# A change to a kernel

A Trainium2 kernel in Tile. Each change is traced through the code before it is run; then its result is given, and at the end why.

## The inputs

From the reference program:

~~~python
D_MODEL = 1024
BATCH = 1
SEQ = 1024
DEPTH = 1
DEC_BATCH = 8
DEC_SEQ = 1
PAST_LEN = 8192
PAGE_SIZE = 128
A_HEADS = 4
A_DK = 128
A_DV = 128
A_KWIDTH = A_HEADS * A_DK
A_WIDTH = A_HEADS * A_DV
CONV_WIDTH = 4
CONV_CH = 2 * A_KWIDTH + A_WIDTH
DELTA_CHUNK = 64
B_GROUPS = 4
B_WIDTH = D_MODEL // 2
B_CHUNK = 128
MEM_LEN = 256
C_HEADS = 4
C_DH = 128
C_WIDTH = C_HEADS * C_DH
N_BRANCH = 3
EPS = 1e-6
SPLIT_SIZES = (A_KWIDTH, A_KWIDTH, A_WIDTH, A_HEADS, A_HEADS, A_WIDTH,
               B_WIDTH, B_WIDTH, B_WIDTH, C_WIDTH, C_WIDTH, N_BRANCH * D_MODEL)
IN_COLS = sum(SPLIT_SIZES)
kernel_name = "hybrid_delta_chunkmlp_memxattn_step"
_first_inputs = setup_inputs
_narrow_inputs = setup_inputs
~~~

The reference program's inputs, by name, type and shape:

~~~text
x_prompt: float32 [1, 1024, 1024]
x_sample: float32 [8, 1, 1024]
cache_mem_k: float32 [1, 8, 256, 4, 128]
cache_mem_v: float32 [1, 8, 256, 4, 128]
state_delta: float32 [1, 8, 4, 128, 128]
state_conv: float32 [1, 8, 3, 1536]
mem_prompt: float32 [1, 256, 1024]
norm_g: float32 [1, 1024]
w_in: float32 [1, 1024, 7688]
conv_w: float32 [1, 4, 1536]
a_log: float32 [1, 4]
dt_bias: float32 [1, 4]
a_norm_g: float32 [1, 128]
ln_v_g: float32 [1, 512]
ln_v_b: float32 [1, 512]
w_spatial: float32 [1, 4, 128, 128]
b_spatial: float32 [1, 4, 128]
mem_norm_g: float32 [1, 1024]
w_mem_kv: float32 [1, 1024, 1024]
w_br_a: float32 [1, 512, 1024]
w_br_b: float32 [1, 512, 1024]
w_br_c: float32 [1, 512, 1024]
b_gate: float32 [1, 3, 1024]
w_out: float32 [1, 1024, 1024]
final_norm_g: float32 [1024]
~~~

## The kernel

This version passes the check below. Parts that the changes do not touch are left out, as marked.

~~~python
from contextlib import ExitStack
import numpy as np
import concourse.bass as bass
import concourse.bacc as bacc
import concourse.tile as tile
from concourse import mybir
from concourse._compat import with_exitstack
from concourse.bass_utils import run_bass_kernel_spmd
from concourse.masks import make_identity
F32 = mybir.dt.float32
F32R = mybir.dt.float32r
I32 = mybir.dt.int32
# ... lines 13 to 16 left out
DRAM = bass.MemoryType.DRAM
P = 128
D = 1024
T = 1024
NB = 8
NT = T + NB
KT = D // P
NW = 344
NS = 3
H = 4
CC = 8
MEM = 256
EPS = 1e-6
DKS = 128 ** -0.5
NEG = -1.0e30
O_Q, O_K, O_V, O_AB, O_AG = 0, 512, 1024, 1536, 1544
O_BU, O_BV, O_BG, O_CQ, O_CG, O_MG = 2056, 2568, 3080, 3592, 4104, 4616
# ... lines 34 to 82 left out
class Streams:
    def __init__(self):
        self.items = []
    def add(self, gen):
        self.items.append([gen, 0])
# ... lines 88 to 96 left out
    def until(self, cond):
        while not cond():
            assert self.items
            self.tick()
@with_exitstack
def tile_mixer_step(ctx: ExitStack, tc: tile.TileContext, a):
    nc = tc.nc
    V, S, G, PE, SP = nc.vector, nc.scalar, nc.gpsimd, nc.tensor, nc.sync
    ctx.enter_context(tc.manual_schedule())
    run = Streams()
    tick = run.tick
    done = set()
    def pool(name, bufs=1, **kw):
        return tc.tile_pool(name=name, bufs=bufs, **kw)
    def scoped(st, name, bufs=1, side="left"):
        return st.enter_context(pool(name, bufs, side=side, reuse_waits="tile"))
    const = ctx.enter_context(pool("const"))
    hst = ExitStack()
    big = scoped(hst, "big", side="right")
    wp = ctx.enter_context(pool("wp", 2))
    sm = ctx.enter_context(pool("sm", 2))
    dr = ctx.enter_context(pool("dr", 1, space=DRAM))
# ... lines 119 to 121 left out
    def tp():
        return ps.tile([P, 512], F32, tag="tp", name="tp", bufs=2)
    def dl():
        return ps.tile([P, 512], F32, tag="dl", name="dl", bufs=4)
    def f32(ap):
        return ap.bitcast(F32)
    def split(hi, lo, src):
        S.copy(out=hi, in_=src)
        V.tensor_tensor(out=lo, in0=src, in1=f32(hi), op=ALU.subtract)
    def rsqrt_ops(out, x, tag):
# ... lines 132 to 136 left out
        for _ in range(3):
            yield V.tensor_tensor(out=t, in0=out, in1=out, op=ALU.mult)
            yield V.scalar_tensor_tensor(out=t, in0=t, scalar=0.5, in1=x, op0=ALU.mult, op1=ALU.mult)
            yield V.scalar_tensor_tensor(
                out=out, in0=t, scalar=1.5, in1=out, op0=ALU.subtract, op1=ALU.mult, reverse0=True
            )
    def rsqrt(out, x, tag):
        for _ in rsqrt_ops(out, x, tag):
            pass
    def rsqrt_slow(out, x, tag, per=4):
        for i, _ in enumerate(rsqrt_ops(out, x, tag)):
            if i % per == per - 1:
                yield
# ... lines 150 to 153 left out
    colv = const.tile([P, 89], F32, name="colv")
    c_bg, c_cw, c_an = 16, 40, 88
    hTh = big.tile([P, KT, NT], F32R, name="hTh")
    hTl = big.tile([P, KT, NT], F32R, name="hTl")
    def transpose(out, in_):
        p = in_.shape[0]
        PE.transpose(out, in_, ident[:p, :p])
# ... lines 161 to 184 stand in the diff
            nk = order[i][3]
            raws[i] = wp.tile([P, KT, P], F32, tag="raw", name="raw", bufs=3)[:, :nk]
            S.dma_start(out=raws[i], in_=order[i][2])
    def w_split(i, slow=True):
        if i < len(order) and i not in splits:
            nk = order[i][3]
            hi = wp.tile([P, KT, P], F32R, tag="whi", name="whi")[:, :nk]
            lo = wp.tile([P, KT, P], F32R, tag="wlo", name="wlo")[:, :nk]
            splits[i] = (hi, lo)
            S.copy(out=hi, in_=raws[i])
# ... lines 195 to 209 stand in the diff
    def mm3(out, wh, wl, rh, rl, nk, ticks=True, ks=None):
        ks = list(range(nk)) if ks is None else ks
        for k in ks:
            for i, (w, r) in enumerate(((wh, rh), (wh, rl), (wl, rh))):
                PE.matmul(out, lhsT=w(k), rhs=r(k), start=(k == 0 and i == 0), stop=(k == nk - 1 and i == 2))
            if ticks and k % 2 == 1:
                tick()
    def h_group(w, n):
        sl = slice(n * NW, (n + 1) * NW)
# ... lines 219 to 226 stand in the diff
        n_t = len(srcs)
        ss = np_.tile([P, n_t], F32, tag="nss", name="nss")
        r = np_.tile([P, n_t], F32, tag="nrs", name="nrs")
        xs = []
        V.memset(ss, 1.0)
        for i, src in enumerate(srcs):
            n = src.shape[0]
            if loaded is None:
                x = np_.tile([P, D], F32, tag="x", name="x")[:n]
# ... lines 236 to 238 left out
            xn = np_.tile([P, D], F32, tag="xn", name="xn", bufs=2)[:n]
            S.activation(out=xn, in_=x, func=AF.Square, accum_out=ss[:n, i:i + 1])
            xs.append((x, n))
            yield
        V.tensor_scalar(out=ss, in0=ss, scalar1=1.0 / D, scalar2=EPS, op0=ALU.mult, op1=ALU.add)
        yield from rsqrt_slow(r, ss, tag, 1)
        for i, (x, n) in enumerate(xs):
            xn = np_.tile([P, D], F32, tag="xn", name="xn", bufs=2)[:n]
# ... lines 247 to 250 left out
            for b in range(2):
# ... lines 252 to 255 left out
                cs = slice(c0 + i * P, c0 + i * P + n)
# ... lines 257 to 266 left out
        SP.dma_start(out=x[:srcs[i].shape[0]], in_=srcs[i])
# ... lines 268 to 270 left out
    SP.dma_start(out=ng_bc, in_=a["norm_g"].partition_broadcast(P))
# ... lines 272 to 277 left out
    SP.dma_start(out=vrow[0:8], in_=a["norm_g"].rearrange("(k p) -> k p", p=P))
    SP.dma_start(out=vrow[8:16], in_=a["mem_norm_g"].rearrange("(k p) -> k p", p=P))
    SP.dma_start(out=vrow[16:40], in_=a["b_gate"].rearrange("b (k p) -> (b k) p", p=P))
    SP.dma_start(out=vrow[40:88], in_=a["conv_w"].rearrange("j (k p) -> (j k) p", p=P))
    SP.dma_start(out=vrow[88:89], in_=a["a_norm_g"].unsqueeze(0))
    scr = np_.tile([24, 1536], F32, name="scr", bufs=1)
    SP.dma_start(out=scr, in_=a["state_conv"].rearrange("b j c -> (b j) c"))
# ... lines 285 to 291 left out
        V.tensor_copy(out=colv, in_=t[:, :89])
# ... lines 293 to 296 left out
        V.tensor_copy(out=scT, in_=t[:, :288].rearrange("p (i n) -> p i n", i=12))
# ... lines 298 to 309 left out
    for _ in n_a:
        pass
    for i in range(2):
        for _ in w_split(i, slow=False):
# ... lines 314 to 318 left out
    ya_d, bv_d, ug_d, yc_d, yb_d = (
        [dr.tile([P, NT], F32, name=f"{n}{h}") for h in range(H)] for n in ("ya", "bv", "ug", "yc", "yb")
    )
    gate_d = {}
    def stage():
        return wp.tile([P, NT], F32, tag="stg", name="stg", bufs=3)
    def bc4(x):
        return x.unsqueeze(2).to_broadcast([P, x.shape[1], P])
# ... lines 327 to 329 left out
    def conv_gen(ti, dstk, raw, key):
# ... lines 331 to 333 left out
        S.copy(out=crow, in_=t[:11, :P])
        cs = slice(ti * P, (ti + 1) * P)
        SP.dma_start(out=a["sc_prompt"][:, cs], in_=crow[0:3])
        SP.dma_start(out=a["sc_sample"][:, 2, cs], in_=crow[3:11])
# ... lines 338 to 341 left out
        V.tensor_scalar(out=d, in0=raw[:, 0:T], scalar1=cw[0], scalar2=None, op0=ALU.mult)
        V.tensor_scalar(out=e, in0=s[:, 0], scalar1=cw[0], scalar2=None, op0=ALU.mult)
# ... lines 344 to 349 left out
        S.activation(out=dstk, in_=dstk, func=AF.Silu)
        done.add(key)
    def qkv_tile(name, h):
        if name == "k":
            kq_t[h] = xp.tile([P, 2, NT], F32, tag="kq", name="kq")
            v_t[h] = xp.tile([P, NT], F32, tag="vt", name="vt")
        ti, dstk = {
            "k": (4 + h, kq_t[h][:, 0]),
            "v": (8 + h, v_t[h]),
            "q": (h, kq_t[h][:, 1]),
        }[name]
        raw = xp.tile([P, 3 + NT], F32, tag="xraw", name="xraw", bufs=2)
        G.memset(raw[:, 0:3], 0.0)
        def evac(n, sl, o):
            S.copy(out=raw[:, 3 + n * NW:3 + (n + 1) * NW], in_=o)
            if n == NS - 1:
                run.add(conv_gen(ti, dstk, raw, (name, h)))
        return evac
    e_k, e_v = qkv_tile("k", 0), qkv_tile("v", 0)
    w_pos[0] = 2
    w2 = [splits.pop(0), splits.pop(1)]
    for n in range(NS):
        last = ("na", 2), ("nb", 2), ("ncc", 2)
        run.until(lambda: last[n] in done)
# ... lines 374 to 380 stand in the diff
    G.affine_select(
        out=mask, in_=mask, pattern=[[1, P]], compare_op=ALU.is_ge, fill=NEG, base=0, channel_multiplier=-1
    )
    ut = dp.tile([P, P], F32, name="ut")
# ... lines 385 to 388 left out
    SP.dma_start(out=al_bc[:, 0], in_=a["a_log"].partition_broadcast(P))
    SP.dma_start(out=al_bc[:, 1], in_=a["dt_bias"].partition_broadcast(P))
# ... lines 391 to 394 left out
    wab = dp.tile([P, KT, 8], F32, name="wab")
    SP.dma_start(out=wab, in_=w_in_v[:, :, O_AB:O_AB + 8])
    wab2 = dp.tile([P, KT, 16], F32R, name="wab2")
    split(wab2[:, :, 0:8], wab2[:, :, 8:16], wab)
    ab = dp.tile([16, 9 * P], F32, tag="r", name="ab")
    G.memset(ab[:, NT:], 0.0)
    beta = dp.tile([P, H, 9], F32, name="beta")
# ... lines 402 to 405 left out
    ekd = dp.tile([P, H, CC], F32, name="ekd")
# ... lines 407 to 409 left out
    for n in range(NS):
        sl = slice(n * NW, (n + 1) * NW)
# ... lines 412 to 417 left out
        S.copy(out=ab[:, sl], in_=o)
    def gates_gen():
        sel = dp.tile([16, 8], F32, name="sel")
        V.tensor_tensor(out=sel, in0=ident[:16, 0:8], in1=ident[:16, 8:16], op=ALU.add)
# ... lines 422 to 426 left out
        V.tensor_copy(out=abt, in_=t[:, :72].rearrange("p (i t h) -> p t h i", i=9, t=2))
        yield
        S.activation(out=beta, in_=abt[:, 0], func=AF.Exp, scale=-1.0)
        z = abt[:, 1]
        V.tensor_tensor(out=z, in0=z, in1=al_bc[:, 1].unsqueeze(2).to_broadcast([P, H, 9]), op=ALU.add)
        e1 = dp.tile([P, H, 9], F32, name="e1")
        V.tensor_scalar(out=e1, in0=z, scalar1=-1.0, scalar2=None, op0=ALU.mult)
        V.tensor_tensor(out=e1, in0=z, in1=e1, op=ALU.min)
        S.activation(out=e1, in_=e1, func=AF.Exp)
        S.activation(out=al_bc[:, 0], in_=al_bc[:, 0], func=AF.Exp)
        yield
        V.tensor_scalar(out=beta, in0=beta, scalar1=1.0, scalar2=None, op0=ALU.add)
        V.reciprocal(out=beta, in_=beta)
        s1 = dp.tile([P, H, 9], F32, name="s1")
        V.tensor_scalar(out=s1, in0=e1, scalar1=2.0, scalar2=None, op0=ALU.add)
        V.reciprocal(out=s1, in_=s1)
        V.tensor_tensor(out=s1, in0=s1, in1=e1, op=ALU.mult)
        s2 = dp.tile([P, H, 9], F32, name="s2")
        V.tensor_tensor(out=s2, in0=s1, in1=s1, op=ALU.mult)
        V.tensor_scalar(out=e1, in0=s2, scalar1=2.0 / 17.0, scalar2=None, op0=ALU.mult)
# ... lines 447 to 451 left out
        V.scalar_tensor_tensor(out=e1, in0=e1, scalar=2.0, in1=s1, op0=ALU.add, op1=ALU.mult)
        V.scalar_tensor_tensor(out=z, in0=z, scalar=0.0, in1=e1, op0=ALU.max, op1=ALU.add)
# ... lines 454 to 457 left out
        V.tensor_copy(out=gp, in_=g[:, :, :CC])
# ... lines 459 to 465 left out
        S.copy(out=gcr, in_=t[:32, 128:256])
        SP.dma_start(out=gcd, in_=gcr)
        sbg = dr.tile([NB, 2, H], F32, name="sbg")
        SP.dma_start(out=sbg[:, 0], in_=beta[:NB, :, 8])
        SP.dma_start(out=sbg[:, 1], in_=g[:NB, :, 8])
        tg = t[:, 32:64].rearrange("p (h c) -> p h c", h=H)
        V.tensor_copy(out=gc, in_=t[:, 0:32].rearrange("p (h c) -> p h c", h=H))
        V.tensor_tensor(out=ekd, in0=tg, in1=gc, op=ALU.subtract)
        S.activation(out=egl, in_=tg, func=AF.Exp)
        S.activation(out=eg, in_=gc, func=AF.Exp)
        S.activation(out=ekd, in_=ekd, func=AF.Exp)
        sbb = dp.tile([P, NB, 2, H], F32, name="sbb")
        SP.dma_start(out=sbb, in_=sbg.rearrange("b t h -> (b t h)").partition_broadcast(P))
        done.add("gates")
        yield 5
        V.tensor_copy(out=bs, in_=sbb[:, :, 0].rearrange("p b h -> p h b"))
        S.activation(out=as_, in_=sbb[:, :, 1].rearrange("p b h -> p h b"), func=AF.Exp)
        done.add("sgates")
    ag_t = {}
    def sample_gen(h):
        kq, vs = kq_s[h]
        ks, qs = kq[:, 0], kq[:, 1]
        st = dp.tile([P, NB, P], F32, tag="st", name="st")
        SP.dma_start(out=st, in_=a["state_delta"][:, h].rearrange("b k v -> k b v"))
        pr = sm.tile([P, 3, NB], F32, tag="pr", name="pr")
        V.tensor_tensor(out=pr[:, 0], in0=ks, in1=ks, op=ALU.mult)
        V.tensor_tensor(out=pr[:, 1], in0=qs, in1=qs, op=ALU.mult)
        V.tensor_tensor(out=pr[:, 2], in0=ks, in1=qs, op=ALU.mult)
# ... lines 494 to 497 left out
        V.tensor_scalar(out=ssn, in0=t[:, 0:24], scalar1=EPS, scalar2=None, op0=ALU.add)
        kqd = sm.tile([P, NB], F32, tag="kqd", name="kqd")
        V.tensor_copy(out=kqd, in_=t[:, 16:24])
# ... lines 501 to 503 left out
        V.tensor_scalar(out=rn[:, 8:16], in0=rn[:, 8:16], scalar1=DKS, scalar2=None, op0=ALU.mult)
        kqn = sm.tile([P, 2, NB], F32, tag="kqn", name="kqn")
        V.tensor_tensor(out=kqn, in0=kq, in1=rn.rearrange("p (t b) -> p t b", t=2), op=ALU.mult)
        V.tensor_tensor(out=kqd, in0=kqd, in1=rn[:, 0:8], op=ALU.mult)
        V.tensor_tensor(out=kqd, in0=kqd, in1=rn[:, 8:16], op=ALU.mult)
# ... lines 509 to 515 left out
        V.tensor_tensor(out=d, in0=r[:, 0], in1=as_[:, h], op=ALU.mult)
        o = sm.tile([P, NB], F32, tag="do", name="do")
        V.tensor_tensor(out=o, in0=r[:, 1], in1=as_[:, h], op=ALU.mult)
        V.tensor_tensor(out=d, in0=vs, in1=d, op=ALU.subtract)
        V.tensor_tensor(out=d, in0=d, in1=bs[:, h], op=ALU.mult)
        yield
        V.tensor_tensor(out=kqd, in0=kqd, in1=d, op=ALU.mult)
        V.tensor_tensor(out=o, in0=o, in1=kqd, op=ALU.add)
        o2 = sm.tile([P, NB], F32, tag="do2", name="do2")
        V.tensor_tensor(out=o2, in0=o, in1=o, op=ALU.mult)
# ... lines 526 to 530 left out
        S.copy(out=drow, in_=t[:NB, P:2 * P])
        V.tensor_scalar(out=o2, in0=t[:, 0:8], scalar1=1.0 / P, scalar2=EPS, op0=ALU.mult, op1=ALU.add)
        dd = dr.tile([NB, P], F32, tag="ddr", name="ddr", bufs=4)
        SP.dma_start(out=dd, in_=drow)
        dbc = dp.tile([P, NB, P], F32, tag="dbc", name="dbc")
        SP.dma_start(out=dbc, in_=dd.rearrange("b v -> (b v)").partition_broadcast(P))
# ... lines 537 to 550 left out
        while ("ag", h) not in done:
            yield
        V.scalar_tensor_tensor(
            out=ag_t[h][:, T:NT], in0=o, scalar=colv[:, c_an:c_an + 1], in1=ag_t[h][:, T:NT], op0=ALU.mult, op1=ALU.mult
        )
        done.add(("sample", h))
    def junk():
        return dp.tile([P, P], F32, tag="junk", name="junk", bufs=2)
    def delta_gen(h):
        while not {("k", h), ("v", h), ("q", h), "gates"} <= done:
            yield
        yield 1
        kq, vt = kq_t[h], v_t[h]
        kqs = sm.tile([P, 2, NB], F32, tag="kqs", name="kqs")
        G.tensor_copy(out=kqs, in_=kq[:, :, T:NT])
        vss = sm.tile([P, NB], F32, tag="vss", name="vss")
        G.tensor_copy(out=vss, in_=vt[:, T:NT])
# ... lines 568 to 573 stand in the diff
        r = dp.tile([P, CC, P], F32, tag="r", name="r")
        ssk = sm.tile([P, CC], F32, tag="ssk", name="ssk")
        cj = sm.tile([P, CC], F32, tag="cj", name="cj")
        ck = sm.tile([P, CC], F32, tag="ck", name="ck")
        nk = sm.tile([P, CC], F32, tag="nk", name="nk")
        halves = [slice(0, 4), slice(4, 8)]
        kt = []
        for cs in halves:
            t = dl().rearrange("p (c n) -> p c n", c=4)
            kt.append(t)
# ... lines 584 to 607 stand in the diff
            )
            if c % 4 == 3:
# ... lines 610 to 622 stand in the diff
            sl = slice(c * P, (c + 1) * P)
            PE.matmul(t, lhsT=kq[:, 0, sl], rhs=kq[:, :, sl], start=True, stop=True)
            V.scalar_tensor_tensor(
                out=LA[:, :, c], in0=t, scalar=cj[:, c:c + 1],
                in1=E[:, c].unsqueeze(1).to_broadcast([P, 2, P]), op0=ALU.mult, op1=ALU.mult,
# ... lines 628 to 632 left out
        ld = dr.tile([CC, 4, 32, 32], F32, tag="ld", name="ld", bufs=2)
        for b in range(4):
            SP.dma_start(out=ld[:, b].rearrange("c j i -> j c i"), in_=LA[bsl[b], 0, :, bsl[b]])
        Lt = dp.tile([P, 32, 32], F32, tag="E", name="Lt")
        ldv = ld.rearrange("c b j i -> (c b) j i")
        for q in range(4):
            SP.dma_start(out=Lt[bsl[q]], in_=ldv)
        X = dp.tile([P, 8, 32], F32, tag="X", name="X")
# ... lines 641 to 662 stand in the diff
            V.tensor_tensor(
                out=tm,
                in0=X[:, 0:m, j:j + 1].to_broadcast([P, m, n]),
                in1=Lt[:, j:j + 1, j + 1:32].to_broadcast([P, m, n]),
                op=ALU.mult,
            )
            V.tensor_tensor(out=X[:, 0:m, j + 1:32], in0=X[:, 0:m, j + 1:32], in1=tm, op=ALU.subtract)
            if j % 2 == 1:
                yield
        ud = dr.tile([CC, 4, 8, 4, 32], F32, tag="ud", name="ud", bufs=2)
        udv = ud.rearrange("c b m q i -> (c b) q m i")
        for q in range(4):
# ... lines 675 to 681 stand in the diff
        V.transpose(out=TA[b1, :, b1], in_=U[b1, :, b1])
        yield 1
        pn = dp.tile([P, CC, 32], F32, tag="pn", name="pn")
        t1 = dl()[:, :256].rearrange("p (c n) -> p c n", c=CC)
        t2 = dl()[:, :256].rearrange("p (c n) -> p c n", c=CC)
        for c in range(CC):
            PE.matmul(t1[b1, c], lhsT=LA[b0, 0, c, b1], rhs=TA[b0, c, b0], start=True, stop=True)
            PE.matmul(t2[b3, c], lhsT=LA[b2, 0, c, b3], rhs=T2[b2, c], start=True, stop=True)
# ... lines 690 to 692 left out
        t3 = dl()[:, :512].rearrange("p (t c n) -> p t c n", t=2, c=CC)
        t4 = dl()[:, :256].rearrange("p (c n) -> p c n", c=CC)
        for c in range(CC):
            PE.matmul(t3[b1, 0, c], lhsT=U[b1, c, b1], rhs=pn[b1, c], start=True, stop=True)
            PE.matmul(t4[b2, c], lhsT=pn[b3, c], rhs=U[b3, c, b3], start=True, stop=True)
            PE.matmul(t3[b0, 1, c], lhsT=pn[b1, c], rhs=U[b1, c, b1], start=True, stop=True)
        V.tensor_copy(out=TA[b1, :, b0], in_=t3[b1, 0])
        S.copy(out=U[b2, :, b3], in_=t4[b2])
        S.copy(out=U[b0, :, b1], in_=t3[b0, 1])
# ... lines 702 to 704 left out
        t1 = dl().rearrange("p (c n) -> p c n", c=CC)
# ... lines 706 to 751 left out
        V.tensor_scalar(out=ms, in0=ms, scalar1=1.0 / P, scalar2=EPS, op0=ALU.mult, op1=ALU.add)
        ro = sm.tile([P, CC], F32, tag="ro", name="ro")
        yield from rsqrt_slow(ro, ms, "ro")
        V.tensor_tensor(out=ro, in0=ro, in1=rq, op=ALU.mult)
        V.tensor_tensor(out=o_t, in0=o_t, in1=bc4(ro), op=ALU.mult)
        while ("ag", h) not in done:
            yield
        yield 1
        for half in range(2):
            t = dl()
            for c in range(4):
                transpose(t[:, c * P:(c + 1) * P], o_t[:, half * 4 + c])
            sl = slice(half * 512, half * 512 + 512)
            V.scalar_tensor_tensor(
                out=ag_t[h][:, sl], in0=t, scalar=colv[:, c_an:c_an + 1], in1=ag_t[h][:, sl], op0=ALU.mult, op1=ALU.mult
            )
            yield
        while ("sample", h) not in done:
            yield
        SP.dma_start(out=ya_d[h], in_=ag_t[h])
        done.add(("delta", h))
    def delta_all():
# ... lines 774 to 841 stand in the diff
    SP.dma_start(out=mg_bc, in_=a["mem_norm_g"].partition_broadcast(P))
    run.add(
# ... lines 844 to 850 stand in the diff
    SP.dma_start(out=ws00[:, 0], in_=a["w_spatial"][:, 0, 0].partition_broadcast(NB))
    SP.dma_start(out=ws00[:, 1], in_=a["b_spatial"][:, 0].partition_broadcast(NB))
    bsp = bp.tile([P, H, P], F32, name="bsp")
    SP.dma_start(out=bsp, in_=a["b_spatial"].rearrange("g t -> (g t)").partition_broadcast(P))
    ln_bc = bp.tile([P, 2, 512], F32, name="ln_bc")
    SP.dma_start(out=ln_bc[:, 0], in_=a["ln_v_g"].partition_broadcast(P))
    SP.dma_start(out=ln_bc[:, 1], in_=a["ln_v_b"].partition_broadcast(P))
    wsT = bp.tile([P, H, P], F32, name="wsT")
    for g_ in range(H):
        G.affine_select(
            out=wsr[:, g_], in_=wsr[:, g_], pattern=[[-1, P]], compare_op=ALU.is_ge, fill=0.0, base=0,
            channel_multiplier=1,
        )
    def b_gen():
        yield 4
        t = tp().rearrange("p (g n) -> p g n", g=H)
        for g_ in range(H):
            transpose(t[:, g_], wsr[:, g_])
        S.copy(out=wsT, in_=t)
        yield
        vn = []
        def b_load(i):
            n = P if i < 8 else NB
            bt = bp.tile([P, H, P], F32, tag="bt", name="bt", bufs=2)[:, :, :n]
# ... lines 875 to 913 left out
        for g_ in range(H):
            ug = bp.tile([P, NT], F32, tag="ug", name="ug")
            SP.dma_start(out=ug, in_=ug_d[g_])
            yield 4
            cs = slice(g_ * P, (g_ + 1) * P)
            for half in range(2):
                t = tp().rearrange("p (c n) -> p c n", c=4)
                for c in range(4):
                    PE.matmul(t[:, c], lhsT=vn[half * 4 + c][:, cs], rhs=wsT[:, g_], start=True, stop=True)
                sl = slice(half * 512, half * 512 + 512)
                s = bp.tile([P, 512], F32, tag="sp", name="sp")
                V.tensor_tensor(
                    out=s.rearrange("p (c n) -> p c n", c=4), in0=t,
                    in1=bsp[:, g_].unsqueeze(1).to_broadcast([P, 4, P]), op=ALU.add,
                )
                V.tensor_tensor(out=ug[:, sl], in0=ug[:, sl], in1=s, op=ALU.mult)
                yield 1
            t = tp()
            transpose(t[:, :NB], sv[:, g_])
            V.tensor_tensor(out=ug[:, T:NT], in0=t[:, :NB], in1=ug[:, T:NT], op=ALU.mult)
            SP.dma_start(out=yb_d[g_], in_=ug)
            yield
# ... lines 936 to 965 stand in the diff
        V.tensor_scalar(out=mx, in0=mx, scalar1=DKS, scalar2=None, op0=ALU.mult)
        return mx
    def sm_exp(p, s, mx):
        su = sm.tile([P, 1], F32, tag="sum", name="sum", bufs=3)[: s.shape[0]]
        S.activation(out=p, in_=s, func=AF.Exp, bias=mx, scale=DKS, accum_out=su)
        return su
    def sm_norm(p, su):
        V.reciprocal(out=su, in_=su)
        V.tensor_scalar(out=p, in0=p, scalar1=su, scalar2=None, op0=ALU.mult)
    q_t, y_t = {}, {}
    def cache_load(src, h, hb):
        t = cp.tile([P, 4, 2, P], F32, tag="kv", name="kvt", bufs=3)
# ... lines 978 to 982 left out
    def csample_gen(h):
        kts = [cache_load(a["cache_mem_k"], h, 0), cache_load(a["cache_mem_k"], h, 1)]
        while ("cq", h) not in done:
            yield
        qsm = q_t[h][2]
        t = tp()
# ... lines 989 to 1046 left out
    def att_gen(h):
        qh, ql, _ = q_t[h]
        pth, ptl, tt = {}, {}, {}
        pq = {}
        for i in range(CC + 2):
# ... lines 1052 to 1061 left out
            if i >= 2:
# ... lines 1063 to 1070 left out
                sl = slice(jj * P, jj * P + P)
                split(pth[half][:, :, sl], ptl[half][:, :, sl], t)
            yield
            if i in (5, 9):
# ... lines 1075 to 1078 left out
                o = dl()
                mm3(
                    o, lambda m: vh[:, m, h], lambda m: vl[:, m, h],
# ... lines 1082 to 1084 left out
                sl = slice(half * 512, half * 512 + 512)
                V.tensor_tensor(out=yf[:, sl], in0=o, in1=yf[:, sl], op=ALU.mult)
                yield
        while ("csample", h) not in done:
            yield
        SP.dma_start(out=yc_d[h], in_=y_t[h])
        done.add(("att", h))
    def cq(h):
        qh = cp.tile([P, NT], F32R, tag="qh", name="qh")
        ql = cp.tile([P, NT], F32R, tag="ql", name="ql")
        qsm = sm.tile([P, NB], F32, tag="qsm", name="qsm")
        q_t[h] = (qh, ql, qsm)
        def evac(n, sl, o):
            split(qh[:, sl], ql[:, sl], o)
            if n == NS - 1:
# ... lines 1100 to 1106 stand in the diff
        def evac(n, sl, o):
            S.activation(out=yf[:, sl], in_=o, func=AF.Silu)
            if n:
# ... lines 1110 to 1134 stand in the diff
        for k in range(H):
            raw = stage()
            SP.dma_start(out=raw, in_=src[k])
            hi = yp.tile([P, NT], F32R, tag=f"yh{k}", name=f"yh{k}")
            lo = yp.tile([P, NT], F32R, tag=f"yl{k}", name=f"yl{k}")
            hs.append(hi)
            ls.append(lo)
            yield 3
            S.copy(out=hi, in_=raw)
            yield
# ... lines 1145 to 1158 stand in the diff
            mm3(o, lambda k: w[0][:, k], lambda k: w[1][:, k], lambda k: yh[k][:, sl], lambda k: yl[k][:, sl], H)
            if br == 0:
                V.tensor_tensor(out=merged[:, f, sl], in0=o, in1=sg[:, sl], op=ALU.mult)
# ... lines 1162 to 1199 stand in the diff
    def m_split(i):
        mh = op1.tile([P, KT, P], F32R, tag="mh", name="mh", bufs=2)
        ml = op1.tile([P, KT, P], F32R, tag="ml", name="ml", bufs=2)
        split(mh, ml, merged[:, :, i * P:(i + 1) * P])
        m_hl[i] = (mh, ml)
    def finish(i, o, xr, n):
        for j in range(2):
            cs = slice(j * 512, j * 512 + 512)
            V.tensor_tensor(out=xr[:, cs], in0=o[j], in1=xr[:, cs], op=ALU.add)
        yield
        yo = op.tile([P, D], F32, tag="yo", name="yo")[:n]
        ss = sm.tile([P, 1], F32, tag="fss", name="fss")[:n]
        S.activation(out=yo, in_=xr, func=AF.Square, accum_out=ss)
        yield
        V.tensor_scalar(out=ss, in0=ss, scalar1=1.0 / D, scalar2=EPS, op0=ALU.mult, op1=ALU.add)
        r = sm.tile([P, 1], F32, tag="frs", name="frs")[:n]
        yield from rsqrt_slow(r, ss, "n")
        V.scalar_tensor_tensor(out=yo, in0=xr, scalar=r, in1=fg_bc[:n], op0=ALU.mult, op1=ALU.mult)
        SP.dma_start(out=a["y_prompt"][i * P:(i + 1) * P] if i < 8 else a["y_sample"], in_=yo)
        done.add(("out", i))
    def x_again(src, n):
        xr = op.tile([P, D], F32, tag="xr", name="xr")[:n]
# ... lines 1222 to 1227 stand in the diff
        o = [dl(), dl()]
# ... lines 1229 to 1237 stand in the diff
        run.add(finish(i, o, xr, P))
        if i == CC - 2:
            xs_ = x_again(srcs[8], NB)
            ms_ = op.tile([P, KT, 16], F32R, name="msamp", bufs=1)
            split(ms_[:, :, 0:8], ms_[:, :, 8:16], merged[:, :, T:NT])
            o = []
            s16 = op.tile([16, D], F32, name="s16", bufs=1)
            for j in range(2):
# ... lines 1246 to 1253 stand in the diff
            for j in range(2):
                t = tp()[:NB]
                PE.matmul(t, lhsT=sel8, rhs=s16[:, j * 512:j * 512 + 512], start=True, stop=True)
                o.append(t)
            run.add(finish(8, o, xs_, NB))
    run.until(lambda: not run.items)
    mst.close()
def kernel(**inputs):
# ... lines 1262 to 1264 left out
    for name, shape in _INS:
        aps[name] = nc.dram_tensor(name, list(shape), F32, kind="ExternalInput").ap()
        arrays[name] = np.asarray(inputs[name]).reshape(shape)
    for name, shape in _OUTS:
        aps[name] = nc.dram_tensor(name, list(shape), F32, kind="ExternalOutput").ap()
# ... lines 1270 to 1273 left out
    return tuple(res[name].reshape(shape) for (name, _), shape in zip(_OUTS, _OUT_SHAPES))
~~~

## The check

Each version is built for the chip and then run in the instruction-level simulator with its race detector on. The run must end, and the outputs must be finite and agree with the reference within bounds. A version can fail by a data race, a semaphore race, a deadlock, NaN or inf, wrong values, a read of memory that it has not written, or a refusal by the build. The simulator fills memory that was never written with NaN and refuses most reads of bytes that still belong to an earlier tile. Tile gives a tile its slot at its first write; tiles of one tag take their slots in the order in which the code first writes them, while other ready work may be reordered; a deadlock over slots is found when the kernel is built. The race detector takes semaphore waits and drains, with what follows from them, as order. Queue order serves between TensorE's matmuls and transposes, except in the row-tile case below; on another engine it does not order a compute instruction's write after an earlier compute instruction's read, whatever the distance. It also counts as data races, when nothing orders them, two engines on one PSUM bank and 32-partition quadrant, reads included; two matmuls from different row tiles of one tiling mode into one bank and quadrant; and two Pool instructions in which different Q7 cores both read or both write the same 16 partitions, the cores being counted from each operand's start partition. A wait on an engine's compute instruction covers its earlier compute instructions. Most reads of SBUF or PSUM bytes last written under another tensor's name are refused, padding included.

## Change 1, to the kernel above

~~~diff
--- before.py
+++ after.py
@@ -161,24 +161,43 @@
     w_in_v = a["w_in"].rearrange("(k p) n -> p k n", p=P)
     w_kv_v = a["w_mem_kv"].rearrange("(k p) n -> p k n", p=P)
     w_br_v = [a[n].rearrange("(k p) n -> p k n", p=P) for n in ("w_br_a", "w_br_b", "w_br_c")]
-    N_GA, N_GC = 3, 3
-    order = []
-    def w_in_tiles(*cols):
-        order.extend(("in", c, w_in_v[:, :, c:c + P], KT) for c in cols)
     gate_col = [(br, f) for br in (0, 2, 1) for f in range(KT)]
-    w_in_tiles(O_K, O_V, O_Q, O_AG, O_BV, O_BV + P, O_BV + 2 * P)
-    w_in_tiles(O_K + P, O_V + P, O_Q + P, O_AG + P, O_BV + 3 * P, O_BG, O_BU)
-    w_in_tiles(O_K + 2 * P, O_V + 2 * P, O_Q + 2 * P, O_AG + 2 * P, O_BG + P, O_BU + P, O_BG + 2 * P, O_BU + 2 * P)
-    w_in_tiles(O_K + 3 * P, O_V + 3 * P, O_Q + 3 * P, O_AG + 3 * P, O_BG + 3 * P, O_BU + 3 * P)
-    w_in_tiles(*[O_MG + br * D + f * P for br, f in gate_col[:N_GA]])
-    order.extend(("kv", j, w_kv_v[:, :, j * P:(j + 1) * P], KT) for j in range(8))
+    n_gate = [0]
+    def gates(n):
+        n_gate[0] += n
+        return [("gate", i) for i in range(n_gate[0] - n, n_gate[0])]
+    plan_a = [
+        [("k", 0), ("v", 0), ("q", 0), ("ag", 0), ("bv", 0), ("bv", 1), ("bv", 2)],
+        [("k", 1), ("v", 1), ("q", 1), ("ag", 1), ("bv", 3), ("bg", 0), ("bu", 0)] + gates(1),
+        [("k", 2), ("v", 2), ("q", 2), ("ag", 2), ("bg", 1), ("bu", 1), ("bg", 2), ("bu", 2)],
+        [("k", 3), ("v", 3), ("q", 3), ("ag", 3), ("bg", 3), ("bu", 3)] + gates(5),
+    ]
+    plan_c = [("kv", 0), ("kv", 1)] + gates(1) + [("kv", 2), ("kv", 3), ("kv", 4), ("kv", 5)] + gates(1)
+    plan_c += [("kv", 6), ("kv", 7)] + gates(1)
     for h in range(H):
-        w_in_tiles(O_CQ + h * P, O_CG + h * P)
-    w_in_tiles(*[O_MG + br * D + f * P for br, f in gate_col[N_GA:N_GA + N_GC]])
-    for i, (br, f) in enumerate(gate_col):
-        if i >= N_GA + N_GC:
-            w_in_tiles(O_MG + br * D + f * P)
-        order.append(("br", (br, f), w_br_v[br][:, :, f * P:(f + 1) * P], H))
+        plan_c += [("cq", h)] + gates(1) + [("cg", h)]
+    plan_c += gates(2)
+    plan_m = []
+    for i in range(3 * KT):
+        if i >= n_gate[0]:
+            plan_m.append(("gate", i))
+        plan_m.append(("br", i))
+    assert plan_m[-6:] == [(n, i) for i in (21, 22, 23) for n in ("gate", "br")]
+    plan_m[-6:] = [("gate", 21), ("gate", 22), ("gate", 23), ("br", 21), ("br", 22), ("br", 23)]
+    col0 = dict(k=O_K, v=O_V, q=O_Q, ag=O_AG, bv=O_BV, bg=O_BG, bu=O_BU, cq=O_CQ, cg=O_CG)
+    def w_of(kind, i):
+        if kind == "kv":
+            return w_kv_v[:, :, i * P:(i + 1) * P], KT
+        if kind == "br":
+            br, f = gate_col[i]
+            return w_br_v[br][:, :, f * P:(f + 1) * P], H
+        if kind == "gate":
+            br, f = gate_col[i]
+            c = O_MG + br * D + f * P
+        else:
+            c = col0[kind] + i * P
+        return w_in_v[:, :, c:c + P], KT
+    order = [(k, i) + w_of(k, i) for k, i in sum(plan_a, []) + plan_c + plan_m]
     raws, splits, w_pos = {}, {}, [0]
     def w_load(i):
         if i < len(order) and i not in raws:
@@ -195,15 +214,15 @@
             if slow:
                 yield
             V.tensor_tensor(out=lo, in0=raws[i], in1=f32(hi), op=ALU.subtract)
-    def w_next(kind, key):
+    def w_next(*key):
         i = w_pos[0]
         w_pos[0] += 1
-        assert order[i][:2] == (kind, key), (order[i][:2], kind, key)
+        assert order[i][:2] == key
         w_load(i + 2)
         for _ in w_split(i, slow=False):
             pass
         def ahead():
-            yield 1
+            yield
             yield from w_split(i + 1)
         run.add(ahead())
         return splits.pop(i)
@@ -219,8 +238,8 @@
         o = pj()[:, :NW]
         mm3(o, lambda k: w[0][:, k], lambda k: w[1][:, k], lambda k: hTh[:, k, sl], lambda k: hTl[:, k, sl], KT)
         return sl, o
-    def project(col, evac):
-        w = w_next("in", col)
+    def project(kind, i, evac):
+        w = w_next(kind, i)
         for n in range(NS):
             evac(n, *h_group(w, n))
     def norm_gen(np_, srcs, g_bc, dst_h, dst_l, c0, tag, loaded=None):
@@ -374,7 +393,7 @@
         for w, ev in zip(w2, (e_k, e_v)):
             ev(n, *h_group(w, n))
     nst.close()
-    project(O_Q, qkv_tile("q", 0))
+    project("q", 0, qkv_tile("q", 0))
     dp = scoped(dst, "dp")
     mask = dp.tile([P, P], F32, name="mask")
     G.memset(mask, 0.0)
@@ -568,6 +587,7 @@
         kq_s[h] = (kqs, vss)
         gcb = dp.tile([P, CC, P], F32, tag="gcb", name="gcb")
         SP.dma_start(out=gcb, in_=gcd[h * CC:(h + 1) * CC].rearrange("c i -> (c i)").partition_broadcast(P))
+        E = dp.tile([P, CC, P], F32, tag="E", name="E")
         ss = sm.tile([P, 2, CC], F32, tag="ss", name="ss")
         Kg = dp.tile([P, CC, P], F32, tag="Kg", name="Kg")
         kd = dp.tile([P, CC, P], F32, tag="kd", name="kd")
@@ -584,24 +604,11 @@
             for c in range(4):
                 cc = cs.start + c
                 transpose(t[:, c], kq[:, 0, cc * P:(cc + 1) * P])
+            for c in range(4):
+                cc = cs.start + c
                 S.activation(out=junk(), in_=t[:, c], func=AF.Square, accum_out=ss[:, 0, cc:cc + 1])
-                if c == 1:
-                    yield
             V.tensor_tensor(out=Kg[:, cs], in0=t, in1=bc4(eg[:, h, cs]), op=ALU.mult)
-            yield
-        yield
-        V.tensor_scalar(out=ssk, in0=ss[:, 0], scalar1=EPS, scalar2=None, op0=ALU.add)
-        V.reciprocal(out=cj, in_=ssk)
-        V.tensor_tensor(out=cj, in0=cj, in1=beta[:, h, :CC], op=ALU.mult)
-        V.tensor_tensor(out=ck, in0=cj, in1=ekd[:, h], op=ALU.mult)
-        yield
-        for cs, t in zip(halves, kt):
-            V.tensor_tensor(out=kd[:, cs], in0=t, in1=bc4(ck[:, cs]), op=ALU.mult)
-            yield
-        yield from rsqrt_slow(nk, ssk, "nk")
-        V.tensor_tensor(out=nk, in0=nk, in1=ssk, op=ALU.mult)
-        run.add(sample_gen(h))
-        E = dp.tile([P, CC, P], F32, tag="E", name="E")
+            yield 1
         for c in range(CC):
             V.scalar_tensor_tensor(
                 out=E[:, c], in0=gcb[:, c], scalar=gc[:, h, c:c + 1], in1=mask, op0=ALU.subtract, op1=ALU.add
@@ -610,13 +617,11 @@
                 yield
         S.activation(out=E, in_=E, func=AF.Exp)
         S.activation(out=gcb, in_=gcb, func=AF.Exp)
-        for cs in halves:
-            t = dl().rearrange("p (c n) -> p c n", c=4)
-            for c in range(4):
-                cc = cs.start + c
-                transpose(t[:, c], vt[:, cc * P:(cc + 1) * P])
-            V.tensor_tensor(out=r[:, cs], in0=t, in1=bc4(nk[:, cs]), op=ALU.mult)
-            yield
+        V.tensor_scalar(out=ssk, in0=ss[:, 0], scalar1=EPS, scalar2=None, op0=ALU.add)
+        V.reciprocal(out=cj, in_=ssk)
+        V.tensor_tensor(out=cj, in0=cj, in1=beta[:, h, :CC], op=ALU.mult)
+        V.tensor_tensor(out=ck, in0=cj, in1=ekd[:, h], op=ALU.mult)
+        yield
         LA = dp.tile([P, 2, CC, P], F32, tag="LA", name="LA")
         for c in range(CC):
             t = dl()[:, :256].rearrange("p (t i) -> p t i", t=2)
@@ -641,22 +646,37 @@
         G.memset(X, 0.0)
         for q in range(4):
             G.memset(X[bsl[q]].rearrange("p m i -> p (m i)")[:, q:256:36], 1.0)
+        for cs, t in zip(halves, kt):
+            V.tensor_tensor(out=kd[:, cs], in0=t, in1=bc4(ck[:, cs]), op=ALU.mult)
+            yield
+        yield from rsqrt_slow(nk, ssk, "nk")
+        V.tensor_tensor(out=nk, in0=nk, in1=ssk, op=ALU.mult)
+        run.add(sample_gen(h))
+        for cs in halves:
+            t = dl().rearrange("p (c n) -> p c n", c=4)
+            for c in range(4):
+                cc = cs.start + c
+                transpose(t[:, c], vt[:, cc * P:(cc + 1) * P])
+            V.tensor_tensor(out=r[:, cs], in0=t, in1=bc4(nk[:, cs]), op=ALU.mult)
+            yield
         qg = kq[:, 1, :T].rearrange("p (c i) -> p c i", c=CC)
         for cs in halves:
             t = dl().rearrange("p (c n) -> p c n", c=4)
             for c in range(4):
                 cc = cs.start + c
                 transpose(t[:, c], qg[:, cc])
+            for c in range(4):
+                cc = cs.start + c
                 S.activation(out=junk(), in_=t[:, c], func=AF.Square, accum_out=ss[:, 1, cc:cc + 1])
-            yield
+            yield 1
         V.tensor_tensor(out=gcb, in0=qg, in1=gcb, op=ALU.mult)
-        yield 1
+        yield
         ssq = sm.tile([P, CC], F32, tag="ssq", name="ssq")
         V.tensor_scalar(out=ssq, in0=ss[:, 1], scalar1=EPS, scalar2=None, op0=ALU.add)
         rq = sm.tile([P, CC], F32, tag="rq", name="rq")
         yield from rsqrt_slow(rq, ssq, "rq")
         V.tensor_scalar(out=rq, in0=rq, scalar1=DKS, scalar2=None, op0=ALU.mult)
-        yield 3
+        yield 2
         for j in range(31):
             m, n = j // 4 + 1, 31 - j
             tm = dp.tile([P, 256], F32, tag="itmp", name="itmp", bufs=2)[:, :m * n].rearrange("p (m n) -> p m n", m=m)
@@ -675,7 +695,7 @@
             SP.dma_start(out=udv[:, q], in_=X[bsl[q]])
         for b in range(4):
             SP.dma_start(out=U[bsl[b], :, bsl[b]], in_=ud[:, b].rearrange("c m q i -> (m q) c i"))
-        yield 8
+        yield 11
         T2 = dp.tile([P, CC, 32], F32, tag="T2", name="T2")
         V.transpose(out=TA[b0, :, b0], in_=U[b0, :, b0])
         V.transpose(out=T2[b2], in_=U[b2, :, b2])
@@ -774,68 +794,49 @@
         yield from gates_gen()
         for h in range(H):
             yield from delta_gen(h)
-    def f_ag(h):
-        t = dp.tile([P, NT], F32, tag="agt", name="agt", bufs=2)
-        ag_t[h] = t
-        project(O_AG + h * P, lambda n, sl, o: S.activation(out=t[:, sl], in_=o, func=AF.Silu))
-        done.add(("ag", h))
-    def f_bv(g_):
-        t = stage()
-        project(O_BV + g_ * P, lambda n, sl, o: S.copy(out=t[:, sl], in_=o))
-        SP.dma_start(out=bv_d[g_], in_=t)
-    def f_ug(g_):
-        t = stage()
-        project(O_BG + g_ * P, lambda n, sl, o: S.activation(out=t[:, sl], in_=o, func=AF.Silu))
-        project(
-            O_BU + g_ * P,
-            lambda n, sl, o: V.tensor_tensor(out=t[:, sl], in0=o, in1=t[:, sl], op=ALU.mult),
-        )
-        SP.dma_start(out=ug_d[g_], in_=t)
     def gate_tile(i, t):
         br, f = gate_col[i]
         b = c_bg + br * 8 + f
-        project(
-            O_MG + br * D + f * P,
-            lambda n, sl, o: S.activation(out=t[:, sl], in_=o, func=AF.Sigmoid, bias=colv[:, b:b + 1]),
-        )
-    def f_gate(i):
-        t = stage()
-        gate_tile(i, t)
-        gate_d[i] = dr.tile([P, NT], F32, name=f"gate{i}")
-        SP.dma_start(out=gate_d[i], in_=t)
-    def qkv_head(h):
-        project(O_K + h * P, qkv_tile("k", h))
-        project(O_V + h * P, qkv_tile("v", h))
-        project(O_Q + h * P, qkv_tile("q", h))
+        project("gate", i, lambda n, sl, o: S.activation(out=t[:, sl], in_=o, func=AF.Sigmoid, bias=colv[:, b:b + 1]))
+    ug_t = {}
+    def job(kind, i):
+        if kind in ("k", "v", "q"):
+            project(kind, i, qkv_tile(kind, i))
+        elif kind == "ag":
+            t = dp.tile([P, NT], F32, tag="agt", name="agt", bufs=2)
+            ag_t[i] = t
+            project(kind, i, lambda n, sl, o: S.activation(out=t[:, sl], in_=o, func=AF.Silu))
+            done.add(("ag", i))
+        elif kind == "bv":
+            t = stage()
+            project(kind, i, lambda n, sl, o: S.copy(out=t[:, sl], in_=o))
+            SP.dma_start(out=bv_d[i], in_=t)
+        elif kind == "bg":
+            t = ug_t[i] = stage()
+            project(kind, i, lambda n, sl, o: S.activation(out=t[:, sl], in_=o, func=AF.Silu))
+        elif kind == "bu":
+            t = ug_t.pop(i)
+            project(kind, i, lambda n, sl, o: V.tensor_tensor(out=t[:, sl], in0=o, in1=t[:, sl], op=ALU.mult))
+            SP.dma_start(out=ug_d[i], in_=t)
+        elif kind == "gate":
+            t = stage()
+            gate_tile(i, t)
+            gate_d[i] = dr.tile([P, NT], F32, name=f"gate{i}")
+            SP.dma_start(out=gate_d[i], in_=t)
     run.add(delta_all())
-    f_ag(0)
-    f_bv(0)
-    f_bv(1)
-    f_bv(2)
-    qkv_head(1)
-    f_ag(1)
-    f_bv(3)
-    f_ug(0)
-    qkv_head(2)
-    f_ag(2)
-    f_ug(1)
-    f_ug(2)
-    qkv_head(3)
-    f_ag(3)
-    f_ug(3)
-    for i in range(N_GA):
-        f_gate(i)
+    for kind, i in sum(plan_a, [])[3:]:
+        job(kind, i)
     run.until(lambda: ("delta", 3) in done)
     dst.close()
     xst.close()
     cst = ExitStack()
-    kvp = scoped(cst, "kvp")
+    kvp = scoped(cst, "kvp", side="right")
     kTh = kvp.tile([P, H, MEM], F32R, name="kTh")
     kTl = kvp.tile([P, H, MEM], F32R, name="kTl")
     vh = kvp.tile([P, 2, H, P], F32R, name="vh")
     vl = kvp.tile([P, 2, H, P], F32R, name="vl")
     kst = ExitStack()
-    mnp = scoped(kst, "memkv", 2)
+    mnp = scoped(kst, "memkv", 2, side="right")
     memTh = mnp.tile([P, KT, MEM], F32R, name="memTh", bufs=1)
     memTl = mnp.tile([P, KT, MEM], F32R, name="memTl", bufs=1)
     mg_bc = mnp.tile([P, D], F32, name="mg_bc", bufs=1)
@@ -844,7 +845,7 @@
         norm_gen(mnp, [a["mem_prompt"][i * P:(i + 1) * P] for i in range(2)], mg_bc, memTh, memTl, 0, "mem")
     )
     bst = ExitStack()
-    bp = scoped(bst, "bp", side="right")
+    bp = scoped(bst, "bp")
     wsr = bp.tile([P, H, P], F32, tag="sp", name="wsr")
     SP.dma_start(out=wsr, in_=a["w_spatial"].rearrange("g t s -> t g s"))
     ws00 = bp.tile([NB, 2, H], F32, name="ws00")
@@ -936,30 +937,32 @@
         done.add("b")
     run.add(b_gen())
     run.until(lambda: ("mem", 1) in done)
-    for j in range(8):
+    def kv_gen(j, kv):
+        if j < H:
+            split(kTh[:, j], kTl[:, j], kv)
+        yield
+        t = tp()[:, :MEM].rearrange("p (m n) -> p m n", m=2)
+        for m in range(2):
+            transpose(t[:, m], kv[:, m * P:(m + 1) * P])
+        row = mnp.tile([P, 2, P], F32, tag="kvrow", name="kvrow")
+        S.copy(out=row, in_=t)
+        out = a["mk_prompt"][:, j] if j < H else a["mv_prompt"][:, j - H]
+        SP.dma_start(out=out.rearrange("(m p) d -> p m d", p=P), in_=row)
+        if j >= H:
+            split(vh[:, :, j - H], vl[:, :, j - H], row)
+        done.add(("kv", j))
+    def kv_job(j):
         w = w_next("kv", j)
         o = pj()[:, :MEM]
         mm3(o, lambda k: w[0][:, k], lambda k: w[1][:, k], lambda k: memTh[:, k], lambda k: memTl[:, k], KT)
         kv = mnp.tile([P, MEM], F32, tag="kvT", name="kvT")
         S.copy(out=kv, in_=o)
-        def kv_gen(j, kv):
-            if j < H:
-                split(kTh[:, j], kTl[:, j], kv)
-            yield
-            t = tp()[:, :MEM].rearrange("p (m n) -> p m n", m=2)
-            for m in range(2):
-                transpose(t[:, m], kv[:, m * P:(m + 1) * P])
-            row = mnp.tile([P, 2, P], F32, tag="kvrow", name="kvrow")
-            S.copy(out=row, in_=t)
-            out = a["mk_prompt"][:, j] if j < H else a["mv_prompt"][:, j - H]
-            SP.dma_start(out=out.rearrange("(m p) d -> p m d", p=P), in_=row)
-            if j >= H:
-                split(vh[:, :, j - H], vl[:, :, j - H], row)
-            done.add(("kv", j))
         run.add(kv_gen(j, kv))
+    for kind, i in plan_c[:11]:
+        (kv_job if kind == "kv" else lambda i: job("gate", i))(i)
     run.until(lambda: ("kv", 7) in done)
     kst.close()
-    cp = scoped(cst, "cp")
+    cp = scoped(cst, "cp", side="right")
     def sm_max(s, n):
         mx = sm.tile([P, 1], F32, tag="mx", name="mx", bufs=3)[:n]
         V.tensor_reduce(out=mx, in_=s, axis=AX.X, op=ALU.max, negate=True)
@@ -1100,7 +1103,7 @@
                 S.copy(out=qsm, in_=o[:, NW - NB:])
                 done.add(("cq", h))
                 run.add(att_gen(h))
-        project(O_CQ + h * P, evac)
+        project("cq", h, evac)
     def cg(h):
         yf = stage()
         y_t[h] = yf
@@ -1110,25 +1113,13 @@
                 done.add(("cg", h, n - 1))
             if n == NS - 1:
                 done.add(("cg", h))
-        project(O_CG + h * P, evac)
+        project("cg", h, evac)
     def csample_all():
         for h in range(H):
             yield from csample_gen(h)
     run.add(csample_all())
-    for h in range(H):
-        cq(h)
-        cg(h)
-    for i in range(N_GA, N_GA + N_GC):
-        f_gate(i)
-    run.until(lambda: {("att", 3), "b"} <= done)
-    bst.close()
-    cst.close()
     mst = ExitStack()
-    mp = scoped(mst, "mp")
-    merged = mp.tile([P, KT, NT], F32, name="merged")
-    yab = scoped(hst, "yab", side="right")
-    ycst = ExitStack()
-    ycp = scoped(ycst, "ycp")
+    y1p = y1 = None
     y_hl = {}
     def load_y(yp, src, br):
         hs, ls = [], []
@@ -1145,14 +1136,32 @@
             V.tensor_tensor(out=lo, in0=raw, in1=f32(hi), op=ALU.subtract)
             yield
         y_hl[br] = (hs, ls)
+    for kind, i in plan_c[11:]:
+        if y1p is None and "b" in done:
+            bst.close()
+            y1p = scoped(mst, "y1p")
+            run.add(load_y(y1p, ya_d, 0))
+        {"cq": cq, "cg": cg, "gate": lambda i: job("gate", i)}[kind](i)
+    run.until(lambda: {("att", 3), "b"} <= done)
+    if y1p is None:
+        bst.close()
+        y1p = scoped(mst, "y1p")
+        run.add(load_y(y1p, ya_d, 0))
+    cst.close()
+    mp = scoped(mst, "mp")
+    merged = mp.tile([P, KT, NT], F32, name="merged")
+    y2st = ExitStack()
+    y2p = scoped(y2st, "y2p", side="right")
+    sgs = {}
     def gate_load(i):
-        t = stage()
-        SP.dma_start(out=t, in_=gate_d[i])
-        return t
-    def merge(i, sg):
+        if i in gate_d and i not in sgs:
+            sgs[i] = stage()
+            SP.dma_start(out=sgs[i], in_=gate_d[i])
+    def merge(i):
         br, f = gate_col[i]
-        w = w_next("br", (br, f))
+        w = w_next("br", i)
         yh, yl = y_hl[br]
+        sg = sgs.pop(i)
         for n in range(NS):
             sl = slice(n * NW, (n + 1) * NW)
             o = dl()[:, :NW]
@@ -1162,38 +1171,48 @@
             else:
                 V.tensor_tensor(out=sg[:, sl], in0=o, in1=sg[:, sl], op=ALU.mult)
                 V.tensor_tensor(out=merged[:, f, sl], in0=merged[:, f, sl], in1=sg[:, sl], op=ALU.add)
-    for _ in load_y(yab, ya_d, 0):
-        pass
-    for i in range(3 * KT):
+    wo_v = a["w_out"].rearrange("(k p) n -> p k n", p=P)
+    wo = {}
+    def wo_gen(p, ks):
+        for k in ks:
+            raw = op1.tile([P, D], F32, tag="wor", name="wor")
+            SP.dma_start(out=raw, in_=wo_v[:, k])
+            hi = p.tile([P, D], F32R, name=f"woh{k}", bufs=1)
+            lo = p.tile([P, D], F32R, name=f"wol{k}", bufs=1)
+            wo[k] = (hi, lo)
+            yield 3
+            S.copy(out=hi, in_=raw)
+            yield
+            V.tensor_tensor(out=lo, in0=raw, in1=f32(hi), op=ALU.subtract)
+            yield
+        done.add(("wo", ks[-1]))
+    run.until(lambda: 0 in y_hl)
+    op = None
+    for n_, (kind, i) in enumerate(plan_m):
+        if kind == "gate":
+            sgs[i] = stage()
+            gate_tile(i, sgs[i])
+            continue
         if i == 0:
-            run.add(load_y(ycp, yc_d, 2))
+            run.add(load_y(y2p, yc_d, 2))
+        if i == KT:
+            run.until(lambda: 2 in y_hl)
+            run.add(load_y(y1p, yb_d, 1))
         if i == 2 * KT:
             run.until(lambda: 1 in y_hl)
-            ycst.close()
-            op1 = scoped(mst, "op1")
-        if i == KT:
-            run.until(lambda: 2 in y_hl)
-            run.add(load_y(yab, yb_d, 1))
-        if i in gate_d:
-            sg = gate_load(i)
-        else:
-            sg = stage()
-            gate_tile(i, sg)
-        merge(i, sg)
-    hst.close()
-    op = ctx.enter_context(pool("op", 2, side="right", reuse_waits="tile"))
+            y2st.close()
+            op1 = scoped(mst, "op1", 2)
+            run.add(wo_gen(op1, [0]))
+        if i == 3 * KT - 3:
+            hst.close()
+            op = ctx.enter_context(pool("op", 2, side="right", reuse_waits="tile"))
+            run.until(lambda: ("wo", 0) in done)
+            run.add(wo_gen(op, list(range(1, KT))))
+        gate_load(i)
+        gate_load(i + 1)
+        merge(i)
     fg_bc = op.tile([P, D], F32, name="fg_bc", bufs=1)
     SP.dma_start(out=fg_bc, in_=a["final_norm_g"].partition_broadcast(P))
-    wo_v = a["w_out"].rearrange("(k p) n -> p k n", p=P)
-    woh, wol = [], []
-    for k in range(KT):
-        raw = wp.tile([P, KT, P], F32, tag="raw", name="raw", bufs=3).rearrange("p k n -> p (k n)")
-        SP.dma_start(out=raw, in_=wo_v[:, k])
-        hi = op.tile([P, D], F32R, name=f"woh{k}", bufs=1)
-        lo = op.tile([P, D], F32R, name=f"wol{k}", bufs=1)
-        split(hi, lo, raw)
-        woh.append(hi)
-        wol.append(lo)
     sel8 = op.tile([16, NB], F32, name="sel8", bufs=1)
     V.tensor_tensor(out=sel8, in0=ident[:16, 0:8], in1=ident[:16, 8:16], op=ALU.add)
     m_hl = {}
@@ -1222,6 +1241,7 @@
         SP.dma_start(out=xr, in_=src)
         return xr
     m_split(0)
+    run.until(lambda: KT - 1 in wo)
     for i in range(CC):
         xr = x_again(srcs[i], P)
         mh, ml = m_hl.pop(i)
@@ -1229,9 +1249,9 @@
         for k in range(KT):
             for j in range(2):
                 cs = slice(j * 512, j * 512 + 512)
-                PE.matmul(o[j], lhsT=mh[:, k], rhs=woh[k][:, cs], start=(k == 0), stop=False)
-                PE.matmul(o[j], lhsT=mh[:, k], rhs=wol[k][:, cs], start=False, stop=False)
-                PE.matmul(o[j], lhsT=ml[:, k], rhs=woh[k][:, cs], start=False, stop=(k == KT - 1))
+                PE.matmul(o[j], lhsT=mh[:, k], rhs=wo[k][0][:, cs], start=(k == 0), stop=False)
+                PE.matmul(o[j], lhsT=mh[:, k], rhs=wo[k][1][:, cs], start=False, stop=False)
+                PE.matmul(o[j], lhsT=ml[:, k], rhs=wo[k][0][:, cs], start=False, stop=(k == KT - 1))
             tick()
             if k == 2 and i + 1 < CC:
                 m_split(i + 1)
@@ -1246,8 +1266,8 @@
                 cs = slice(j * 512, j * 512 + 512)
                 t = pj()[:16]
                 for k in range(KT):
-                    PE.matmul(t, lhsT=ms_[:, k], rhs=woh[k][:, cs], start=(k == 0), stop=False)
-                    PE.matmul(t, lhsT=ms_[:, k], rhs=wol[k][:, cs], start=False, stop=(k == KT - 1))
+                    PE.matmul(t, lhsT=ms_[:, k], rhs=wo[k][0][:, cs], start=(k == 0), stop=False)
+                    PE.matmul(t, lhsT=ms_[:, k], rhs=wo[k][1][:, cs], start=False, stop=(k == KT - 1))
                     if k % 3 == 2:
                         tick()
                 S.copy(out=s16[:, cs], in_=t)
~~~

### Trace

1. The hunks, in order.
 - Order list: `plan_a`, `plan_c`, `plan_m` and `w_of` replace `w_in_tiles`. Gates are spread between other jobs.
 - `w_next(*key)`, `project(kind, i, evac)`; `ahead` yields once.
 - `delta_gen`: `E` is declared early, Squares follow all four transposes, and the `kd`, `nk` and `r` work moves behind LA and X. The tag `dl` (4 PSUM slots) and the tags `E`, `r`, `kd` are touched. Some yields change.
 - `job` replaces the `f_*` helpers; `ug_t` carries a `stg` tile from "bg" to "bu".
 - `kvp`, `memkv` and `cp` go to the right side, `bp` to the left.
 - `kv_job` is a function; gates run among kv and cq/cg.
 - `y1p` (left, under `mst`) opens once "b" is done. `y2p` (right) replaces `ycp`; `yab` is gone.
 - The merge loop walks `plan_m`. `gate_load` prefetches `stg` tiles.
 - `wo_gen` loads w_out through `wor`, k=0 into `op1`, k=1..7 into `op`.
 - The final matmuls read `wo[k]`.

2. Do job order and weight order agree? `order` is the same lists, and jobs iterate them. The first three entries, k0, v0, q0, are consumed by `w2` (positions 0 and 1, `w_pos[0] = 2`) and `project("q", 0, ...)`. `sum(plan_a, [])[3:]` starts at ("ag", 0). The gate count is 1+5+1+1+1+4+2 = 15, so gates 0 to 14 go to DRAM and `plan_m` holds gates 15 to 23. `plan_c[:11]` is kv0, kv1, gate, kv2 to kv5, gate, kv6, kv7, gate: 2+1+4+1+2+1 = 11. The split is right. The plan_m tail is gates 21, 22, 23, then br 21, 22, 23.

3. Is a `br` merged without its gate? Trip i=0: `gate_load(0)`, `gate_load(1)`, and `merge(0)` pops 0. Trip i=14: `gate_load(15)` does nothing, as 15 is not in `gate_d`. Trip i=15: the gate branch sets `sgs[15]`. Trip i=21: `sgs` holds 21, 22, 23, exactly the 3 `stg` slots, and `load_y` for branch 1 has ended by `run.until(lambda: 1 in y_hl)` at i=16. Closed.

4. Can `kt` starve the `dl` tag? `kt[0]` and `kt[1]` are read by the `kd` ops that now follow the LA loop's 8 `dl()` tiles. LA tile c is written by PE and read by V inside the same trip, so it is released before the next ones need a slot. Tile allocates from a free pool, so two slots remain for LA beside the two held. The project accumulators use `pj`, not `dl`. A strict rotation would make LA tile 2 wait for `kt[0]`, but the allocator is described as a free pool. This closes, with some risk left.

5. Is `E` or `ss` reused wrongly? `Lt` has the tag "E" and is first written after `E` is read by the LA loop, in code order as before. The next head's `E` is first written after `Lt`'s last solve read. `ss[:, 0]` is written by the Square activations before `ssk` is formed. `nk` is multiplied before `r` uses it, and `sample_gen` is still added once. `G.memset(X, 0.0)` and the Lt DMAs do not depend on the moved block. Closed.

6. Do the pool stacks nest? Right: big, kvp, memkv; memkv closes, then cp opens; `cst.close()` drops cp and kvp; y2p opens and closes at i=16; `hst.close()` at i=21 drops big; op opens. Left: bp closes before y1p, then mp, then op1. `b_gen` adds "b" last and `bst.close()` waits for it. The nesting is proper. `hTh` has its last reader in gate 23, which precedes br 21 in the plan. Closed.

7. Does y1p read `ya_d` after it is written? All deltas are done by `run.until(lambda: ("delta", 3) in done)`. `yb_d` is loaded at i=8 after "b". `load_y(y1p, yb_d, 1)` reuses the tags `yh{k}` and `yl{k}` while branch 0's tiles are finished, since i=7 was the last merge of `br` 0. Closed.

8. Does the space fit while merging? Per partition: `wp` has raw 3×4096 = 12288, whi 8192, wlo 8192, stg 3×4128 = 12384, in all 41056. big is 2×8×1032×4 = 66048. merged is 33024, y1p is 8×4128 = 33024, and y2p the same. The total is 206176, plus const and sm. The old layout had the same sum with `yab` and `ycp`. The Trainium skill's SBUF page gives 224 KiB active less 16 KiB of descriptor scratch, about 208 KiB or 212992 bytes. That leaves 6816 for const and sm, as the passing version needed. Closed.

9. Does it fit at i=16? y2p's 33024 goes. `op1` (bufs 2) holds wor 2×4096 = 8192, mh 8192, ml 8192, woh0 and wol0 at 4096 each: 32768 in all. It fits by 256 bytes relative to step 8. Closed.

10. Does it fit after `hst.close()`? The 66048 of big goes and `op` comes. `wo_gen(op, list(range(1, KT)))` makes 7 pairs at 8192, so 57344. fg_bc is 4096, yo 2×4096 = 8192, xr 8192, msamp 8×16×4 = 512, s16 4096 (a [16, D] tile reserves its bytes on every partition) and sel8 32. The sum is 82464.
 On the left: wp 41056, y1p 33024, mp 33024, op1 32768, in all 139872.
 The total is 82464 + 139872 = 222336, before const and sm. That exceeds about 208 KiB by about 9,400 bytes.

11. Is y1p released earlier? It is entered by `scoped(mst, "y1p")`, and the only close of `mst` is the `mst.close()` after the output loop. It also lies beneath mp and op1 on the left, and branch 1 still reads it in merges 21 to 23 after `op` opens. In the old code the corresponding pool `yab` was entered on `hst` and left with `hst.close()`. There the final sum was 41056 + 33024 + 16384 (mh, ml) + 90656 (op with 8 pairs) = 181120, which fitted. The change adds 33024 for y1p and 8192 for wor; moving pair 0 from op to op1 adds nothing. 181120 + 41216 = 222336, which confirms step 10.

12. Could `op` be smaller than summed? Its tags are distinct, and `bufs=1` is given for the weights, fg_bc, sel8, msamp and s16; only yo and xr take the pool's 2. Even with one buffer each for yo and xr the total is 214144, still above about 208 KiB. The weight pairs alone make 139872 + 57344 = 197216, and the others are all needed in the output loop.

13. The remaining places: `run.until(lambda: KT - 1 in wo)` passes when the k=7 tiles are created, before their split is emitted. `wo_gen` yields 3 after `wo[k] = (hi, lo)`. The first output loop emits PE reads of k=7 only after ticks at k=0 to 6, seven ticks against about 5 needed, so whether the writes precede depends on `tick`, whose body is left out. This is a secondary possibility.

14. Weighing: the space excess of step 10 is independent of schedule and is met when the pools are laid out in the build. The `dl` hold and the wo readiness are only possible faults and come later. The forecast is a build refusal for lack of SBUF space. The doubt left is whether the limit applied is 208 KiB or something nearer 224 KiB, in which case about 7040 bytes would remain for const and sm.

Verdict before the run: the build refuses it (chance of passing: 14 in 100).

### Result

The version was refused by the build.

~~~text
ValueError: Not enough space for pool "op" with 80.53125 kb per partition, max_allocated=0 in MemoryType.SB. There was 66.5625 kb per partition left
  Pool allocated at kernel.py:1208
  line 1291, in kernel: tile_mixer_step(tc, aps)
~~~

## Trying a fix

Step 10 found this: its 82464 bytes for `op` are the message's 80.53125 kb, against 66.5625 kb (68160 bytes) left, a shortfall of 14304. Moving two w_out pairs, 16384 bytes, out of `op` covers it; the finished `y1p` tiles can hold them. Step 13's loose readiness test is tightened too.

~~~diff
--- before.py
+++ after.py
@@ -1174,10 +1174,10 @@
     wo_v = a["w_out"].rearrange("(k p) n -> p k n", p=P)
     wo = {}
-    def wo_gen(p, ks):
+    def wo_gen(p, ks, t="wo"):
         for k in ks:
             raw = op1.tile([P, D], F32, tag="wor", name="wor")
             SP.dma_start(out=raw, in_=wo_v[:, k])
-            hi = p.tile([P, D], F32R, name=f"woh{k}", bufs=1)
-            lo = p.tile([P, D], F32R, name=f"wol{k}", bufs=1)
+            hi = p.tile([P, D], F32R, tag=f"{t}h{k}", name=f"woh{k}", bufs=1)
+            lo = p.tile([P, D], F32R, tag=f"{t}l{k}", name=f"wol{k}", bufs=1)
             wo[k] = (hi, lo)
             yield 3
@@ -1208,5 +1208,5 @@
             op = ctx.enter_context(pool("op", 2, side="right", reuse_waits="tile"))
             run.until(lambda: ("wo", 0) in done)
-            run.add(wo_gen(op, list(range(1, KT))))
+            run.add(wo_gen(op, [1] + list(range(H, KT))))
         gate_load(i)
         gate_load(i + 1)
@@ -1242,5 +1242,7 @@
         return xr
     m_split(0)
-    run.until(lambda: KT - 1 in wo)
+    run.until(lambda: ("wo", KT - 1) in done)
+    run.add(wo_gen(y1p, [2, 3], "y"))
+    run.until(lambda: ("wo", 3) in done)
     for i in range(CC):
         xr = x_again(srcs[i], P)
~~~

`op` falls to 66080 bytes, 2080 under what was left. Pairs 2 and 3 take tags `yh2`, `yl2`, `yh3`, `yl3`, whose 4128-byte slots hold 4096 bytes, and are written after merge 23 has emitted the last reads. Both waits now cover the splits. The risk is a fault that the refusal hid, such as `stg` slots held by `load_y` beside `cg` and gates, or `kt` in `dl`. That leaves fair odds. Chance of passing: 72 in 100.

The patched version passed the check.

The run confirms that `op` fits once two pairs move to `y1p`; the patched version was not run on a chip. The patch cures the fault for the check. Pairs 2 and 3 now load only after the merges, giving up any overlap with them. The stricter readiness waits were not tested alone; their need rests on the left-out `tick`. `yo`, `s16` and `fg_bc`, 16384 bytes, could have gone into `y1p` slots instead (not run).

## Why change 1 failed

A pool must fit in what the pools still open leave at the point where it opens. The rule follows from the message, which counts `op` against the space left. Before the change, `yab` sat on `hst` and left with `hst.close()` before `op` opened; that protected even the larger `op` with all eight weight pairs.

On a chip. The build refuses this version, so no program exists and nothing reaches a chip.

The trace in hindsight. The forecast was right: steps 10 and 11 decided it. Step 10's excess left out const and sm; the actual shortage is larger by about 4,900 bytes, which is about what they would take under a limit of about 208 KiB, within step 8's 6816. The doubt in step 14 about the limit is settled as far as it matters, since the message gives the space left. Step 13's second possibility leans on the left-out `tick`; the patched version replaces that test, so its run does not show whether the old one would have failed. The `dl` hold of step 4 stands unchanged in the patched version, which passed.

To carry over. When a change makes a pool larger or keeps it open longer, add up that pool and every other open one wherever a pool opens beside it, in bytes per partition, counting for each tag its largest tile times its bufs.
